# A change to a kernel

A Trainium2 kernel in Tile. Each change is traced through the code before it is run; then its result is given, and at the end why.

## The inputs

From the reference program:

~~~python
D_MODEL = 1024
BATCH = 1
SEQ = 2048
DEPTH = 2
DEC_BATCH = 8
DEC_SEQ = 1
PAST_LEN = 2048
PAGE_SIZE = 128
N_A_LAYERS = DEPTH // 2
N_B_LAYERS = DEPTH - N_A_LAYERS
E_A = D_MODEL
GROUP_CH = 16
N_GROUPS = E_A // GROUP_CH
P_STATE = 64
N_HEADS = 16
HEAD_DIM = D_MODEL // N_HEADS
E_B = N_HEADS * HEAD_DIM
Q_BLOCK = 128
SB_BIAS_INIT = -7.0
EPS = 1e-6
kernel_name = 'yoco_s5_stickbreak_decoder_step'
F32 = jnp.float32
~~~

The reference program's inputs, by name, type and shape:

~~~text
x_prompt: float32 [1, 2048, 1024]
x_sample: float32 [8, 1, 1024]
c_prompt: float32 [1, 1024]
c_sample: float32 [8, 1024]
state_ssm_re: float32 [1, 8, 64, 64]
state_ssm_im: float32 [1, 8, 64, 64]
cache_k: float32 [160, 128, 16, 64]
cache_v: float32 [160, 128, 16, 64]
page_table: int32 [8, 16]
g_pre_a: float32 [1, 1024]
g_post_a: float32 [1, 1024]
w_mod_a: float32 [1, 1024, 3072]
b_mod_a: float32 [1, 3072]
w_in_a: float32 [1, 1024, 2048]
lam_re: float32 [1, 64, 64]
lam_im: float32 [1, 64, 64]
log_dt: float32 [1, 64]
bmat_re: float32 [1, 64, 64, 16]
bmat_im: float32 [1, 64, 64, 16]
cmat_re: float32 [1, 64, 16, 64]
cmat_im: float32 [1, 64, 16, 64]
d_skip: float32 [1, 1024]
w_glu: float32 [1, 1024, 1024]
b_glu: float32 [1, 1024]
w_out_a: float32 [1, 1024, 1024]
g_kv: float32 [1024]
w_mod_kv: float32 [1024, 2048]
b_mod_kv: float32 [2048]
w_kv: float32 [1024, 2048]
g_pre_b: float32 [1, 1024]
g_post_b: float32 [1, 1024]
w_mod_b: float32 [1, 1024, 3072]
b_mod_b: float32 [1, 3072]
w_in_b: float32 [1, 1024, 2048]
sb_bias: float32 [1, 16]
w_out_b: float32 [1, 1024, 1024]
~~~

## The kernel

This version passes the check below. Parts that the changes do not touch are left out, as marked.

~~~python
from contextlib import ExitStack
import numpy as np
import concourse.bass as bass
import concourse.tile as tile
from concourse import mybir
FT = mybir.dt.float32
FR = mybir.dt.float32r
BF = mybir.dt.bfloat16
I32 = mybir.dt.int32
AF = mybir.ActivationFunctionType
OP = mybir.AluOpType
PSUM = bass.MemoryType.PSUM
DRAM = bass.MemoryType.DRAM
D = 1024
SEQ = 2048
NS = 8
NG = 64
GC = 16
PS = 64
NH = 16
HD = 64
NPG = 16
KT = 8
NGP = NG // 2
CH = 256
NC1 = SEQ + NS
EPS = 1e-6
# ... lines 28 to 33 stand in the diff
    def __init__(self, tc, ins, outs, scr):
        self.tc, self.nc, self.I, self.O, self.scr = tc, tc.nc, ins, outs, scr
    def mm(self, out, lhsT, rhs, start, stop):
        self.nc.tensor.matmul(out, lhsT, rhs, start=start, stop=stop, skip_group_check=True)
    def tr(self, out, in_):
        n = in_.shape[0]
        b = in_.start_partition()
        self.nc.tensor.transpose(out, in_, self.idf[b:b + n, b:b + n])
    def rsqrt(self, pool, ss, n, m, tag):
        nc = self.nc
        v = pool.tile([128, m], FT, tag=tag + "v", name="rsv")[:n]
        y = pool.tile([128, m], FT, tag=tag + "y", name="rsy")[:n]
        t = pool.tile([128, m], FT, tag=tag + "t", name="rst")[:n]
        nc.vector.tensor_scalar(v, ss, 1.0 / D, EPS, OP.mult, OP.add)
        nc.vector.tensor_scalar(y.bitcast(I32), v.bitcast(I32), -0.5, 1597463007.0, OP.mult, OP.add)
        for _ in range(3):
            nc.vector.scalar_tensor_tensor(t, y, -0.5, y, OP.mult, OP.mult)
            nc.vector.tensor_tensor(t, t, v, OP.mult)
            nc.vector.scalar_tensor_tensor(y, t, 1.5, y, OP.add, OP.mult)
        return y
    def pool(self, ctx, name, bufs=1, side="left"):
        return ctx.enter_context(self.tc.tile_pool(name=name, bufs=bufs, side=side, reuse_waits="tile"))
# ... lines 56 to 62 stand in the diff
                with tc.tile_pool(name="ps", bufs=2, space=PSUM) as self.ps:
                    self.nC = 2
                    self.consts()
                    self.rp = ctx.enter_context(tc.tile_pool(name="rp", bufs=3))
                    self.wr = {"w0": self.pool(ctx, "wr0")}
                    self.phase_a1()
                    self.wr["w1"] = self.pool(ctx, "wr1")
                    self.phase_a2(c)
                with tc.tile_pool(name="ps1", bufs=5, space=PSUM, reuse_waits="tile") as self.ps:
# ... lines 72 to 74 left out
            self.ps = ctx.enter_context(tc.tile_pool(name="ps2", bufs=2, space=PSUM, reuse_waits="tile"))
            self.phase_b2()
    def consts(self):
# ... lines 78 to 89 left out
        nc.vector.tensor_reduce(self.sel4, self.idf.rearrange("p (a b) -> p a b", a=4), axis=mybir.AxisListType.X, op=OP.add)
        self.idb = cp.tile([128, 128], BF, name="idb")
        nc.vector.tensor_copy(self.idb, self.idf)
        self.msk = cp.tile([128, 256], BF, name="msk")
        nc.vector.memset(self.msk, -1e30)
        nc.gpsimd.affine_select(out=self.msk, in_=self.msk, pattern=[[1, 256]], base=0, channel_multiplier=-1,
                                compare_op=OP.is_ge, fill=0.0)
        self.zero = cp.tile([128, 1], FT, name="zero")
        nc.vector.memset(self.zero, 0.0)
        self.one = cp.tile([128, 1], FT, name="one")
        nc.vector.memset(self.one, 1.0)
    def psA(self):
        return self.ps.tile([128, 512], FT, tag="A", name="psA")
    def psB(self):
        return self.ps.tile([128, 2, 512], FT, tag="B", name="psB")
# ... lines 105 to 111 stand in the diff
        o = 0
        self.vo = {}
        for n, k in (("b_mod_a", 24), ("b_mod_kv", 16), ("b_mod_b", 24), ("g_pre_a", 8), ("g_kv", 8),
                     ("g_pre_b", 8), ("b_glu", 8), ("g_post_a", 8), ("g_post_b", 8)):
            nc.gpsimd.dma_start(rows[o:o + k], dram(I[n], 0, [[128, k], [1, 128]]))
            self.vo[n] = o
            o += k
        p = self.psC()
        self.tr(p[:, :112], rows)
        self.vT = self.cp.tile([128, 112], FT, name="vT")
        nc.vector.tensor_copy(self.vT, p[:, :112])
    def silu_c(self, pool):
        nc, I = self.nc, self.I
# ... lines 125 to 130 left out
        nc.vector.scalar_tensor_tensor(sg, sg, 1.0, c, OP.add, OP.mult)
        p = self.psC()
        self.tr(p[:, :72], sg)
        self.cT = self.cp.tile([128, KT, 32], FT, name="cT")
        nc.vector.memset(self.cT, 0.0)
        nc.vector.tensor_copy(self.cT[:, :, 0:9], p[:, :72].rearrange("p (n k) -> p k n", k=KT))
    def mod_wide(self, pool, w, c0, width, kparts):
        nc = self.nc
        ncols = w.shape[-1]
        p = self.psA()[:, :width]
        step = KT // kparts
        for q in range(kparts):
            wt = pool.tile([128, step, width], FT, tag="mw", name="mw", bufs=4)
            nc.sync.dma_start(wt, dram(w, q * step * 128 * ncols + c0, [[ncols, 128], [128 * ncols, step], [1, width]]))
            for s in range(step):
                k = q * step + s
                g = k % 4
                self.mm(p[32 * g:32 * g + 32, :], self.cT[:, k, :], wt[:, s, :], k < 4, k >= 4)
        m = pool.tile([128, width], FT, tag="msb", name="msb")
        nc.scalar.activation(m, p, AF.Copy)
        nf = width // 128
        p = self.psC()
        for f in range(nf):
            self.mm(p[:, f * 9:(f + 1) * 9], m[:, f * 128:(f + 1) * 128], self.sel[:, 0:9], True, True)
        return p[:, :9 * nf].rearrange("p (f n) -> p f n", n=9)
    def mod_finish(self, p, dst, f0, nf, b_mod, g, one):
        nc = self.nc
        d = dst[:, f0:f0 + nf, :]
# ... lines 159 to 165 left out
    def mods_later(self, pool, todo):
        nc = self.nc
        jobs = [(j, f) for j in todo for f in range(KT)]
        def load(j, f):
            w, c0 = j[0], j[1]
# ... lines 171 to 177 left out
        def finish(m, j, f):
            p = self.psC()[:, :9]
            self.mm(p, m, self.sel[:, 0:9], True, True)
            w, c0, dst, b, g, one, gd = j
# ... lines 182 to 186 left out
                r = self.rp.tile([128, 512], FT, tag="wraw", name="mrow")[:9]
# ... lines 188 to 190 left out
        late = None
        for i, (j, f) in enumerate(jobs):
# ... lines 193 to 203 left out
            late = (m, j, f)
# ... lines 205 to 207 left out
    def s5_params(self, pool, pool2):
        nc, I, cp = self.nc, self.I, self.cp
        V = nc.vector
# ... lines 211 to 274 left out
        for cc in (-1 / 5040, 1 / 120, -1 / 6):
# ... lines 276 to 278 left out
        for cc in (1 / 40320, -1 / 720, 1 / 24, -0.5):
# ... lines 280 to 294 left out
        W = t((128, 2, NGP))
# ... lines 296 to 401 left out
    def kpad_zero(self, pool):
        nc = self.nc
        zz = pool.tile([128, 112], FT, name="zz")
# ... lines 405 to 407 left out
    def s5_prep(self, gp):
        nc, sp = self.nc, self.sp
        V, G = nc.vector, nc.gpsimd
# ... lines 411 to 415 left out
        B = P[:, 18:50].rearrange("p (r c) -> p r c", r=2)
# ... lines 417 to 426 left out
        x1, x2 = tile_([128, 2, 16, 16], "A", 2), tile_([128, 2, 16, 16], "B", 2)
# ... lines 428 to 442 left out
    def s5_mats(self, gp, P, EP, tab, F9):
        nc, sp = self.nc, self.sp
        V, G = nc.vector, nc.gpsimd
# ... lines 446 to 454 left out
        kt = tile_([64, 128], "kt")
# ... lines 456 to 465 left out
    def s5_first(self, gp, P, wE, T, tab, F9):
        nc, sp = self.nc, self.sp
        V, G = nc.vector, nc.gpsimd
# ... lines 469 to 472 left out
        us = dram(self.uS, gp * 2 * 128, [[8, 16], [128, 2], [1, 8]])
# ... lines 474 to 506 left out
    def s5_second(self, gp, T, U, F9, S):
        nc, sp = self.nc, self.sp
# ... lines 509 to 518 left out
    def s5_states(self, pool):
        nc, O = self.nc, self.O
# ... lines 521 to 554 left out
            raw = self.rp.tile([128, 4, width], FT, tag="wraw", name="wraw")
# ... lines 556 to 567 left out
    def x_block(self, xp, xr, cb):
        nc, I = self.nc, self.I
        xt = []
        ss = xp.tile([128, 4], FT, tag="ss", name="ss", bufs=2)
        for i in range(4):
# ... lines 573 to 575 left out
            jk = xp.tile([128, D], BF, tag="h", name="jk", bufs=2)
            nc.scalar.activation(jk, x, AF.Square, accum_out=ss[:, i:i + 1])
            xt.append(x)
        rs = self.rsqrt(xp, ss, 128, 4, "rs")
# ... lines 580 to 599 left out
    def phase_a1(self):
        nc, tc, I, cp = self.nc, self.tc, self.I, self.cp
        self.W = {}
# ... lines 603 to 606 left out
        self.x1 = self.scr("x1", [NC1, D])
        self.gD = self.scr("gD", [2, 9, D])
        with ExitStack() as c1:
# ... lines 610 to 617 left out
            W = lambda slot: self.split_w(wp, I["w_in_a"], 2 * D, slot * 128, 128)
# ... lines 619 to 663 left out
        for c0, n in (((0, 512),) if cb < 3 else ((0, 256), (256, 264))):
# ... lines 665 to 680 left out
    def linears(self, wp, ep, w):
        I = self.I
        W = lambda slot: self.split_w(wp, I["w_in_a"], 2 * D, slot * 128, 128)
        for half in range(2):
# ... lines 685 to 697 left out
        for _ in units:
            pass
    def s5_units(self):
        a = self.s5_mats(*self.s5_prep(0))
        prev = None
        for gp in range(NGP):
# ... lines 704 to 708 left out
            prev = cur
# ... lines 710 to 714 left out
        I, o = self.I, self.vo
# ... lines 716 to 718 left out
        for half in range(2):
# ... lines 720 to 728 left out
        for _ in mods:
            pass
    def sample_cols(self, pool, xs, sc, sh, hhi, hlo, cols, extra=None):
        nc = self.nc
        ss = pool.tile([8, 1], FT, tag="sss", name="sss")
        nc.scalar.activation(self.rp.tile([128, D], BF, tag="wraw", name="jk")[:8], xs, AF.Square, accum_out=ss)
        rs = self.rsqrt(pool, ss, 8, 1, "rss")
        nc.vector.tensor_scalar(xs, xs, rs, None, OP.mult)
        p = self.psC()
        for k in range(KT):
            self.tr(p[:, k * 8:(k + 1) * 8], xs[:, k * 128:(k + 1) * 128])
        pv = p[:, :64].rearrange("p (k s) -> p k s", s=8)
        for s_, b_, hi, lo in ([(sc, sh, hhi, hlo)] + ([extra] if extra else [])):
            t = pool.tile([128, KT, 8], FT, tag="sct", name="sct")
            nc.vector.tensor_mul(t, pv, s_[:, :, 1:9])
            nc.vector.tensor_add(t, t, b_[:, :, 1:9])
            nc.vector.tensor_copy(hi[:, :, cols], t)
            nc.vector.tensor_sub(lo[:, :, cols], t, hi[:, :, cols].bitcast(FT))
    def slots(self, slot):
        return [f"{slot}{g}{k}" for k in range(KT) for g in "hl"]
    def stage_w(self, slot, w, ncols, c0):
        nc = self.nc
        his, los = [], []
        for k in range(KT):
            his.append(self.wr[slot].tile([128, D], FR, tag=f"{slot}h{k}", name=f"{slot}h{k}"))
            los.append(self.wr[slot].tile([128, D], FR, tag=f"{slot}l{k}", name=f"{slot}l{k}"))
        self.W[slot] = his, los
        def load():
            for k in range(KT):
                for a in range(2):
                    raw = self.rp.tile([128, 512], FT, tag="wraw", name="wraw")
                    nc.sync.dma_start(raw, dram(w, k * 128 * ncols + c0 + a * 512, [[ncols, 128], [1, 512]]))
                    s = slice(a * 512, a * 512 + 512)
                    nc.scalar.activation(his[k][:, s], raw, AF.Copy)
                    nc.vector.tensor_sub(los[k][:, s], raw, his[k][:, s].bitcast(FT))
                    yield
        return load()
    def load_w(self, *a):
        for _ in self.stage_w(*a):
            pass
    def fm_r(self, out, whi, wlo, c, hhi, hlo):
        n = 3 * KT
        i = 0
        for k in range(KT):
            for a, b in ((whi, hhi), (whi, hlo), (wlo, hhi)):
                self.mm(out, a[k][:, c], b[:, k], i == 0, i == n - 1)
                i += 1
    def tm_r(self, out, M, hhi, hlo, cols, whi, wlo):
        n = 3 * KT
        i = 0
        for k in range(KT):
            for a, b in ((hhi, whi), (hhi, wlo), (hlo, whi)):
# ... lines 781 to 805 stand in the diff
    def phase_a2(self, outer):
        nc, tc, I = self.nc, self.tc, self.I
        with ExitStack() as c2:
            xp = self.pool(c2, "a2x", side="right")
            yp = self.pool(c2, "a2y", side="right")
            c3 = c2.enter_context(ExitStack())
            gp = self.pool(c3, "a2g", side="right")
            rp = self.pool(c3, "a2r", side="right")
# ... lines 814 to 816 left out
            mods = self.mods_later(rp, [
# ... lines 818 to 821 left out
                (wb, 2 * D, self.mg[1], o["b_mod_b"] + 16, o["g_post_b"], 0.0, self.gD[1])])
            Ga = xp.tile([128, D], FT, name="Ga")
            nc.sync.dma_start(Ga, dram(self.gD, 0, [[0, 128], [1, D]]))
            bg = self.vo["b_glu"]
            def gate_in(H, jj):
                n = 264 if (H, jj) == (0, 0) else 256
                hi = gp.tile([128, KT, 264], FR, tag="ghi", name="ghi")
                lo = gp.tile([128, KT, 264], FR, tag="glo", name="glo")
                ts = []
                for k in range(KT):
# ... lines 832 to 835 left out
                    ts.append(t)
# ... lines 837 to 839 left out
            self.load_w("w1", I["w_out_a"], D, 0)
            for c, (H, jj) in enumerate(todo):
                n = 264 if c == 0 else 256
                yhi = yp.tile([128, KT, 264], FR, tag="yhi", name="yhi")
                ylo = yp.tile([128, KT, 264], FR, tag="ylo", name="ylo")
                hi, lo, ts = g
                for f in range(KT):
                    z = yp.tile([128, 264], FT, tag="z", name="z", bufs=2)
                    self.load_cols(z, self.zT, f, H, jj)
                    p = self.psA()[:, :n]
                    self.fm_r(p, *self.W["w0"], slice(f * 128, f * 128 + 128), hi[:, :, :n], lo[:, :, :n])
# ... lines 851 to 867 left out
                for q in range(2):
                    off = (H * 1024 + 2 * jj + q) * D
                    rows = [[8 * D, 128], [1, D]]
# ... lines 871 to 889 left out
    def norm_rows(self, t):
        nc, xp = self.nc, self.xp
        xt = []
        ss = xp.tile([128, 2], FT, tag="ss", name="ss")
# ... lines 894 to 896 left out
            nc.scalar.activation(self.rp.tile([128, D], BF, tag="wraw", name="jk"), x, AF.Square, accum_out=ss[:, i:i + 1])
            xt.append(x)
        rs = self.rsqrt(xp, ss, 128, 2, "rs")
# ... lines 900 to 907 left out
    def norm_cols(self, t, xt, mods, keep=None, kept=False):
        nc, xp, hp = self.nc, self.xp, self.hp
# ... lines 910 to 934 left out
    def phase_b1(self):
        nc, tc, I, O = self.nc, self.tc, self.I, self.O
        self.kT = self.scr("kT", [NH, 2 * HD, SEQ])
        self.qT = self.scr("qT", [NH // 2, HD, 4, SEQ])
        self.qs = self.scr("qs", [NS, D])
        self.zbT = self.scr("zbT", [D, NC1])
        self.xnT = self.scr("xnT", [D, SEQ])
        with ExitStack() as c:
            hp1 = self.pool(c, "b1h1", side="right")
            op = self.pool(c, "b1o", 2, side="right")
            sp = self.pool(c, "b1s", side="right")
# ... lines 946 to 982 left out
            late = []
            def k_block(f, t, n, h):
# ... lines 985 to 993 left out
                if late:
                    k_rows(*late.pop())
                late.append((f, t, kf))
            def v_block(i, t, h):
                M = 128 if i < 2 else 8
                p = [self.psA(), self.psA()]
                self.tm_r(p, M, *h, slice(i * 128, i * 128 + M), *self.W["w1"])
                for a in range(2):
                    v = op.tile([128, 512], FT, tag="v", name="v")[:M]
                    nc.scalar.activation(v, p[a][:M], AF.Copy)
                    dst = dram(O["p_v"], (t * 256 + i * 128) * D + a * 512, [[D, 128], [1, 512]]) if i < 2 else \
                        dram(O["s_v"], a * 512, [[D, 8], [1, 512]])
                    nc.sync.dma_start(dst, v)
            def sample_rows(dst):
                for half in range(2):
                    ps = self.psC()
                    for fi in range(4):
                        self.tr(ps[:8, fi * 128:fi * 128 + 128], scol[:, half * 4 + fi])
                    qo = op.tile([128, 512], FT, tag="v", name="qo")
                    nc.scalar.activation(qo[:8], ps[:8], AF.Copy)
                    nc.sync.dma_start(dram(dst, half * 512, [[D, 8], [1, 512]]), qo[:8])
            scol = hp1.tile([128, KT, 8], FT, name="scol")
            steps = [(ps, t) for ps in range(2) for t in range(8)]
            mods = (self.mb, self.mkv)
            h = self.h0
            self.load_w("w1", I["w_in_b"], 2 * D, D)
            total = 8 * 2 * NPG + 6
            done = [0, 0]
            def more():
                done[0] += 1
                while done[1] < total * done[0] // (13 * 16):
                    done[1] += 1
                    next(units, None)
            for s, (ps, t) in enumerate(steps):
                n = 264 if t == 1 else 256
                nxt = steps[s + 1] if s + 1 < 16 else None
                cols = iter(())
                for f in range(KT):
                    next(cols, None)
                    (k_block if ps else q_block)(f, t, n, h)
                    if s > 1:
                        more()
                    if f == 0 and nxt:
                        xt = self.norm_again(nxt[1]) if nxt[0] and nxt[1] else self.norm_rows(nxt[1])
                    if f == (2 if ps else 3) and nxt:
                        cols, *nh = self.norm_cols(nxt[1], xt, mods[nxt[0]], None if nxt[0] else op, nxt[0] and nxt[1])
# ... lines 1040 to 1047 stand in the diff
                    self.load_w("w0", I["w_kv"], 2 * D, 0)
                if ps == 0:
                    for f in range(KT):
                        next(cols, None)
                        z_block(f, t, n, h)
                        if s > 1:
                            more()
                else:
                    for i in range(3 if t == 1 else 2):
                        for _ in range(4):
                            if s > 1:
                                more()
                        for _ in range(2):
                            next(cols, None)
                        v_block(i, t, h)
                for _ in cols:
                    pass
                if nxt:
                    h = nh
                if (ps, t) == (0, 7):
                    self.load_w("w1", I["w_kv"], 2 * D, D)
            for _ in units:
                pass
    def sample_setup(self):
        nc, I, cp = self.nc, self.I, self.cp
# ... lines 1073 to 1076 left out
        self.sbias = cp.tile([128, NH], FT, name="sbias")
        nc.sync.dma_start(self.sbias, dram(I["sb_bias"], 0, [[0, 128], [1, NH]]))
        self.scolb = cp.tile([128, 1], FT, name="scolb")
        nc.sync.dma_start(self.scolb, dram(I["sb_bias"], 0, [[0, 8], [1, 16], [1, 1]]))
        self.wsD = self.scr("wsD", [NS, 128, NPG * NH])
    def page(self, dst, cache, s, pg, c0, width):
# ... lines 1083 to 1085 left out
        if len(self.page_dmas) >= 8:
            info = mybir.DependencyInfo(mybir.DependencyClass.NoSync, mybir.DependencyReason.SCHED_ONLY)
            for i in ld:
                self.tc.add_manual_dep(i.ins, self.page_dmas[-8], info, reason="registers")
        d = nc.sync.dma_start(dst, cache[bass.ds(r, 1)].rearrange("a p h d -> (a p) (h d)")[:, c0:c0 + width])
        self.page_dmas.append(d.ins.name)
    def sample_keys(self, sp):
        nc, I = self.nc, self.I
# ... lines 1094 to 1109 left out
        for _ in chain:
            yield
    def sample_weights(self, sp, s, zs):
# ... lines 1113 to 1135 left out
        for a in range(2):
            self.mm(p[:, a:a + 1], E[:, a * 8:a * 8 + 8].rearrange("p g h -> p (g h)"), self.one[:1], True, True)
        Ec = sp.tile([128, 2], FT, tag="Ec", name="Ec")
# ... lines 1139 to 1141 left out
        yield
# ... lines 1143 to 1145 left out
        ws = sp.tile([128, NPG, NH], FT, tag="zs", name="ws", bufs=2)
        nc.scalar.activation(ws.rearrange("p g h -> p (g h)"), p[:, :256], AF.Copy)
        nc.sync.dma_start(self.wsD[s], ws.rearrange("p g h -> p (g h)"))
        yield
    def sample_vals(self, sp):
        nc, I = self.nc, self.I
        for r in range(2):
            W = sp.tile([128, 4, NPG * NH + 16], FT, tag="W", name="W")
            nc.gpsimd.memset(W[:, :, NPG * NH:], 0.0)
            nc.sync.dma_start(W[:, :, :NPG * NH], dram(self.wsD, r * 4 * 128 * 256, [[256, 128], [128 * 256, 4], [1, 256]]))
            for half in range(2):
                zb = sp.tile([128, 4, 4], FT, tag="zbs", name="zbs")
                nc.sync.dma_start(zb, dram(self.zbT, half * 512 * NC1 + SEQ + r * 4, [[NC1, 128], [128 * NC1, 4], [1, 4]]))
                p = self.psA()
                for pg in range(NPG):
                    vps = []
                    for s in range(4):
                        vp = sp.tile([128, 512], FT, tag="vp", name="vp", bufs=8)
                        self.page(vp, I["cache_v"], r * 4 + s, pg, half * 512, 512)
                        vps.append(vp)
                    for s in range(4):
                        self.mm(p[s * 32:s * 32 + 32], W[:, s, pg * 16:pg * 16 + 32], vps[s], pg == 0, pg == NPG - 1)
                    yield
                m = self.rp.tile([128, 8, HD], FT, tag="wraw", name="m")
                nc.vector.tensor_mul(m, p.rearrange("p (h d) -> p h d", h=8),
                                     self.sel[:, half * 8:half * 8 + 8, None].to_broadcast([128, 8, HD]))
                mf = m.rearrange("p h d -> p (h d)")
                p = self.psC()
                for k in range(4):
                    self.mm(p[:, k * 4:k * 4 + 4], mf[:, k * 128:k * 128 + 128], self.sel4, True, True)
                ys = sp.tile([128, 2, 16], FR, tag="ys", name="ys")
                nc.vector.tensor_mul(zb, zb, p[:, :16].rearrange("p (k s) -> p k s", k=4))
                zf = zb.rearrange("p k s -> p (k s)")
                nc.vector.tensor_copy(ys[:, 0], zf)
                nc.vector.tensor_sub(ys[:, 1], zf, ys[:, 0].bitcast(FT))
                for i in range(2):
# ... lines 1182 to 1199 stand in the diff
        for b in range(2):
            self.nc.sync.dma_start(t[b * HD:b * HD + HD].bitcast(FT),
# ... lines 1202 to 1247 stand in the diff
                    last = diag and b + w == n
                    z = self.psZ()[:, :w]
                    self.mm(z, qq[:, q], x[:, b:b + w], True, False)
                    self.mm(z, ql[:, q], x[:, b:b + w], False, not last)
# ... lines 1252 to 1270 stand in the diff
                    wT[h] = ap.tile([128, 8, 256], FT, tag="wT", name="wT", bufs=3)
                for a in ((0, 1) if par is None else (par,)):
                    nn = n - 128 if par is None and a == 0 else n
                    so = 512 * a if par is None else 0
                    for b in range(0, nn // 128, 4):
                        nb = min(4, nn // 128 - b)
                        p = self.psC()
                        for i in range(nb):
                            self.tr(p[:, i * 128:i * 128 + 128], s[:, so + (b + i) * 128:so + (b + i) * 128 + 128])
                        nc.scalar.activation(wT[h][:, b:b + nb, a * 128:a * 128 + 128],
                                             p[:, :nb * 128].rearrange("p (b q) -> p b q", b=nb), AF.Copy)
                if late:
                    late.pop()()
                if par != 0 and h % 2:
                    wt = wT[h - 1], wT[h]
                    late.append(lambda: vals(u, wt))
# ... lines 1287 to 1380 stand in the diff
        'b_mod_kv', 'w_kv', 'g_pre_b', 'g_post_b', 'w_mod_b', 'b_mod_b', 'w_in_b', 'sb_bias', 'w_out_b']
_OUTS = [('y_prompt', (1, SEQ, D)), ('y_sample', (NS, 1, D)), ('p_ssm_re', (1, 1, NG, PS)),
         ('p_ssm_im', (1, 1, NG, PS)), ('p_k', (1, SEQ, NH, HD)), ('p_v', (1, SEQ, NH, HD)),
         ('s_ssm_re', (1, NS, NG, PS)), ('s_ssm_im', (1, NS, NG, PS)), ('s_k', (NS, 1, NH, HD)),
         ('s_v', (NS, 1, NH, HD))]
def kernel(**inputs):
    import concourse.bacc as _bacc
    from concourse.bass_utils import run_bass_kernel_spmd as _run
    nc = _bacc.Bacc("TRN2", target_bir_lowering=False, num_devices=1)
    arrays, ins, outs = {}, {}, {}
    for name in _INS:
        a = np.ascontiguousarray(inputs[name])
        arrays[f"in_{name}"] = a
        ins[name] = nc.dram_tensor(f"in_{name}", a.shape, mybir.dt.from_np(a.dtype), kind="ExternalInput").ap()
    for name, shape in _OUTS:
        outs[name] = nc.dram_tensor(f"out_{name}", shape, FT, kind="ExternalOutput").ap()
    with tile.TileContext(nc) as tc:
        def scr(name, shape, dt=FT):
            return tc.dram_tile(shape, dt, name=name)
        Kern(tc, ins, outs, scr).run()
    r = _run(nc, [arrays], core_ids=[0])
    return tuple(r.results[0][f"out_{name}"] for name, _ in _OUTS)
~~~

## The check

Each version is built for the chip and then run in the instruction-level simulator with its race detector on. The run must end, and the outputs must be finite and agree with the reference within bounds. A version can fail by a data race, a semaphore race, a deadlock, NaN or inf, wrong values, a read of memory that it has not written, or a refusal by the build. The simulator fills memory that was never written with NaN and refuses most reads of bytes that still belong to an earlier tile. Tile gives a tile its slot at its first write; tiles of one tag take their slots in the order in which the code first writes them, while other ready work may be reordered; a deadlock over slots is found when the kernel is built.

## Change 1, to the kernel above

~~~diff
--- before.py
+++ after.py
@@ -28,6 +28,8 @@
 PW = 196
 HS = 4
 LAG = 3
+GROUPS = ((3, 2), (7, 6), (5, 4), (1,), (0,))
+OUT_STEPS = 15
 def dram(ap, offset, dims):
     return bass.AP(tensor=ap.tensor, offset=ap.offset + offset, ap=[list(d) for d in dims])
 class Kern:
@@ -56,7 +58,6 @@
     def run(self):
         with ExitStack() as ctx:
             tc = self.tc
-            self.turn = 1
             self.turns, self.X, self.V, self.Q = {}, {}, {}, {}
             self.cp = ctx.enter_context(tc.tile_pool(name="cp", bufs=1))
             with ExitStack() as c:
@@ -105,7 +106,7 @@
     def psC(self):
         return self.ps.tile([128, 512], FT, tag="C", name="psC", bufs=self.nC)
     def psZ(self):
-        return self.ps.tile([128, 512], FT, tag="Z", name="psZ", bufs=3)
+        return self.ps.tile([128, 512], FT, tag="Z", name="psZ", bufs=2)
     def vectors(self, pool):
         nc, I = self.nc, self.I
         rows = pool.tile([112, 128], FT, name="vrows")
@@ -781,25 +782,21 @@
                 for h in range(2):
                     self.mm(out[h][:M], a[:, k, cols], b[k][:, h * 512:h * 512 + 512], i == 0, i == n - 1)
                 i += 1
-    def out_proj(self, xpool, M, yhi, ylo, cols, whi, wlo, x, G, dst, two=False):
+    def out_proj(self, xpool, M, yhi, ylo, cols, whi, wlo, x, G, dst):
         x = x[:M]
         nc = self.nc
-        self.turn ^= 1
-        if not two:
-            p = self.psB()
-            p = [p[:, 0], p[:, 1]]
-        else:
-            p = [self.psZ(), self.psZ()] if self.turn else [self.psA(), self.psA()]
+        p = self.psB()
+        p = [p[:, 0], p[:, 1]]
         self.tm_r(p, M, yhi, ylo, cols, whi, wlo)
         ss = xpool.tile([128, 2], FT, tag="ss", name="ss")[:M]
         for h in range(2):
-            jk = (self.rp.tile([128, 512], BF, tag="wraw", name="jk") if two else xpool.tile([128, 512], BF, tag="jk", name="jk"))[:M]
+            jk = xpool.tile([128, 512], BF, tag="jk", name="jk")[:M]
             nc.scalar.activation(jk, p[h][:M], AF.Square, accum_out=ss[:, h:h + 1])
         nc.vector.tensor_add(ss[:, 0:1], ss[:, 0:1], ss[:, 1:2])
         rs = self.rsqrt(xpool, ss[:, 0:1], M, 1, "rs")
         for h in range(2):
             c = slice(h * 512, h * 512 + 512)
-            xo = self.rp.tile([128, 512], FT, tag="wraw", name="xo")[:M] if two else xpool.tile([128, 512], FT, tag="xo", name="xo")[:M]
+            xo = xpool.tile([128, 512], FT, tag="xo", name="xo")[:M]
             nc.vector.scalar_tensor_tensor(xo, p[h][:M], rs, G[:M, c], OP.mult, OP.mult)
             (nc.vector if h else nc.gpsimd).tensor_add(x[:, c], x[:, c], xo)
         nc.sync.dma_start(dst, x)
@@ -1040,8 +1037,10 @@
                 if late:
                     k_rows(*late.pop())
                 if s == 15:
-                    self.load_x(0, 0)
-                    self.load_q(0, 0)
+                    self.load_x(0, 0, 1024)
+                    self.load_v(0, 0, 1024)
+                    self.load_q(0, GROUPS[0][0])
+                    self.load_q(0, GROUPS[0][1])
                 if t == 1:
                     sample_rows(O["s_k"] if ps else self.qs)
                 if (ps, t) == (0, 7):
@@ -1182,18 +1181,20 @@
                     nc.sync.dma_start(dram(self.yT, i * D * NC1 + half * 512 * NC1 + SEQ + r * 4, [[NC1, 128], [128 * NC1, 4], [1, 4]]),
                                       ys[:, i].bitcast(FT).rearrange("p (k s) -> p k s", k=4))
     def rot(self, kind, shape, dt=FR):
-        first, n = {"X": (0, 6), "V": (6, 3), "Q": (9, 2), "s": (11, 4), "y": (15, 1), "o": (0, 9)}[kind]
+        first, n = {"X": (0, 6), "V": (6, 3), "Q": (9, 2), "s": (11, 4), "y": (15, 1), "o": (0, 4)}[kind]
         i = self.turns.get(kind, 0)
         self.turns[kind] = i + 1
         return self.wr["w0"].tile(shape, dt, tag=self.slots("w0")[first + i % n], name=kind)
-    def load_x(self, hp, half):
-        nc = self.nc
+    def load_x(self, hp, half, width):
         for h in (2 * hp, 2 * hp + 1):
             t = self.rot("X", [128, 1024])
-            nc.sync.dma_start(t.bitcast(FT), dram(self.kT, h * 128 * SEQ + half * 1024, [[SEQ, 128], [1, 1024]]))
+            self.nc.sync.dma_start(t[:, :width].bitcast(FT),
+                                   dram(self.kT, h * 128 * SEQ + half * 1024, [[SEQ, 128], [1, width]]))
             self.X[h, half] = t
+    def load_v(self, hp, half, width):
         t = self.rot("V", [128, 8, 128], FT)
-        nc.sync.dma_start(t, dram(self.O["p_v"], half * 1024 * D + hp * 128, [[D, 128], [128 * D, 8], [1, 128]]))
+        self.nc.sync.dma_start(t[:, :width // 128], dram(self.O["p_v"], half * 1024 * D + hp * 128,
+                                                         [[D, 128], [128 * D, width // 128], [1, 128]]))
         self.V[hp, half] = t
     def load_q(self, hp, m):
         t = self.rot("Q", [128, 4, 256])
@@ -1202,46 +1203,51 @@
                                    dram(self.qT, hp * HD * 4 * SEQ + m * 256, [[4 * SEQ, HD], [SEQ, 4], [1, 256]]))
         for a in range(2):
             self.Q[2 * hp + a, m] = (t[:, a], t[:, 2 + a])
+    def plan_b2(self):
+        us, jobs, qs, starts = [], [], {}, []
+        for g in GROUPS:
+            starts.append(len(us))
+            for hp in range(NH // 2):
+                for half in ((1, 0) if g[0] >= 4 else (0,)):
+                    i0 = len(us)
+                    for m in g:
+                        for h in (2 * hp, 2 * hp + 1):
+                            for par in ((None,) if half == m // 4 and m % 4 < 2 else range(2)):
+                                qs.setdefault((hp, m), [len(us), 0])[1] = len(us)
+                                us.append((hp, m, half, h, par, min((2 * m + (par is None or par) + 1) * 128 - half * 1024, 1024)))
+                    jobs.append((hp, half, max(u[5] for u in us[i0:]), i0, len(us) - 1))
+        return us, jobs, list(qs.items()), starts
     def phase_b2(self):
         nc, tc, I, O = self.nc, self.tc, self.I, self.O
         self.yT = self.scr("yT", [2, D, NC1])
+        X, V, Q = self.X, self.V, self.Q
+        us, jobs, qs, starts = self.plan_b2()
+        NU = len(us)
         with ExitStack() as c:
             rows = self.pool(c, "b3r", side="right")
             ap = self.pool(c, "b2a", side="right")
             c2 = c.enter_context(ExitStack())
             sp = self.pool(c2, "b2s", side="right")
-            samples = self.sample_vals(sp)
-            wload = self.stage_w("w1", I["w_out_b"], D, 0)
-            X, V, Q = self.X, self.V, self.Q
-            def front(u):
+            def score(u):
                 hp, m, half, h, par, n = u
                 qq, ql = Q[h, m]
                 x = X[h, half]
                 s = self.rot("s", [128, 1024], FT)
-                cc = ap.tile([128, 1028], FT, tag="cc", name="cc", bufs=LAG + 2)
+                cc = ap.tile([128, 1028], FT, tag="cc", name="cc", bufs=3)
                 bias = self.sbias[:, h:h + 1]
                 if par is None:
                     for a in range(2):
                         q = slice(a * 128, a * 128 + 128)
                         L = n if a else n - 128
-                        z = self.psZ()
-                        zz = z[:, :n]
+                        zz = self.psZ()[:, :n]
                         self.mm(zz, qq[:, q], x[:, :n], True, False)
                         self.mm(zz, ql[:, q], x[:, :n], False, False)
                         self.mm(zz[:, L - 128:n], self.idb, self.msk[:, :n - L + 128], False, True)
                         nc.scalar.activation(s[:, a * 512:a * 512 + n], zz, AF.Sigmoid, scale=0.125, bias=bias)
                     N = 2 * n + 2
-                    v3 = lambda t, o: t[:, :N].rearrange("p (a n) -> p a n", a=2)[:, :, o:o + n]
-                    s3 = s.rearrange("p (a n) -> p a n", a=2)[:, :, :n]
                     nc.gpsimd.memset(cc[:, n:N:n + 1], 1.0)
-                    nc.gpsimd.tensor_scalar(v3(cc, 0), s3, -1.0, 1.0, OP.mult, OP.add)
-                    for a in range(2):
-                        rev = cc[:, a * (n + 1):a * (n + 1) + n][:, ::-1]
-                        nc.vector.tensor_tensor_scan(rev, rev, zero.to_broadcast([128, n]), 1.0, OP.mult, OP.add)
-                    nc.vector.tensor_mul(s3, s3, v3(cc, 1))
-                    for a in range(2):
-                        carry[h, a] = cc[:, a * (n + 1):a * (n + 1) + 1]
-                    return s
+                    nc.gpsimd.tensor_scalar(v3(cc, n, 0), s3(s, n), -1.0, 1.0, OP.mult, OP.add)
+                    return s, cc
                 diag = half * 1024 + n == (2 * m + par + 1) * 128
                 q = slice(par * 128, par * 128 + 128)
                 for b, w in {640: ((0, 384), (384, 256))}.get(n, [(b, min(512, n - b)) for b in range(0, n, 512)]):
@@ -1252,19 +1258,37 @@
                     if last:
                         self.mm(z[:, w - 128:w], self.idb, self.msk[:, :128], False, True)
                     nc.scalar.activation(s[:, b:b + w], z, AF.Sigmoid, scale=0.125, bias=bias)
+                nc.gpsimd.memset(cc[:, n:n + 1], 1.0)
                 nc.gpsimd.tensor_scalar(cc[:, :n], s[:, :n], -1.0, 1.0, OP.mult, OP.add)
-                if diag:
-                    nc.gpsimd.memset(cc[:, n:n + 1], 1.0)
-                    init = 1.0
-                else:
-                    prev = carry[h, par]
-                    nc.vector.tensor_copy(cc[:, n:n + 1], prev)
-                    init = prev
-                rev = cc[:, 0:n][:, ::-1]
-                nc.vector.tensor_tensor_scan(rev, rev, zero.to_broadcast([128, n]), init, OP.mult, OP.add)
-                nc.vector.tensor_mul(s[:, :n], s[:, :n], cc[:, 1:n + 1])
-                carry[h, par] = cc[:, 0:1]
-                return s
+                return s, cc
+            s3 = lambda s, n: s.rearrange("p (a n) -> p a n", a=2)[:, :, :n]
+            v3 = lambda t, n, o: t[:, :2 * n + 2].rearrange("p (a n) -> p a n", a=2)[:, :, o:o + n]
+            def weigh(u, s, cc):
+                hp, m, half, h, par, n = u
+                own = n - n // 128 * 3 // 8 * 128
+                if par is None:
+                    for a in range(2):
+                        rev = cc[:, a * (n + 1):a * (n + 1) + n][:, ::-1]
+                        nc.vector.tensor_tensor_scan(rev, rev, zero.to_broadcast([128, n]), 1.0, OP.mult, OP.add)
+                    w, v = s3(s, n), v3(cc, n, 1)
+                    if half:
+                        for a in range(2):
+                            carry[h, m, a] = ap.tile([128, 1], FT, tag="car", name="car", bufs=12)
+                            nc.vector.tensor_copy(carry[h, m, a], cc[:, a * (n + 1):a * (n + 1) + 1])
+                    nc.vector.tensor_mul(w[:, :, :own], w[:, :, :own], v[:, :, :own])
+                    if own < n:
+                        nc.gpsimd.tensor_mul(w[:, :, own:], w[:, :, own:], v[:, :, own:])
+                    return
+                first = half or m < 4
+                rev = cc[:, 0:n + 1][:, ::-1]
+                nc.vector.tensor_tensor_scan(rev, rev, zero.to_broadcast([128, n + 1]),
+                                             1.0 if first else carry.pop((h, m, par)), OP.mult, OP.add)
+                if half:
+                    carry[h, m, par] = ap.tile([128, 1], FT, tag="car", name="car", bufs=12)
+                    nc.vector.tensor_copy(carry[h, m, par], cc[:, 0:1])
+                nc.vector.tensor_mul(s[:, :own], s[:, :own], cc[:, 1:own + 1])
+                if own < n:
+                    nc.gpsimd.tensor_mul(s[:, own:n], s[:, own:n], cc[:, own + 1:n + 1])
             def back(u, s):
                 hp, m, half, h, par, n = u
                 if not par:
@@ -1287,94 +1311,171 @@
             def vals(u, wt):
                 hp, m, half, h, par, n = u
                 top = m >= 4 and half == 0
-                if not top:
-                    o_[0] = self.psA()
-                o = o_[0]
+                new = not top and (hp, m // 2) not in o_
+                if (hp, m // 2) not in o_:
+                    o_.clear()
+                    o_[hp, m // 2] = self.ps.tile([128, 512], FT, tag="O", name="psO", bufs=1)
+                c1 = m % 2 * 256
+                o = o_[hp, m // 2][:, c1:c1 + 256]
                 v = V[hp, half]
                 nk = n // 128
                 for kt in range(nk):
                     c0 = 128 if kt == nk - 1 and (half or m < 4) else 0
                     for g in range(2):
-                        self.mm(o[g * 64:g * 64 + 64, c0:256], v[:, kt, g * 64:g * 64 + 64], wt[g][:, kt, c0:256],
-                                kt == 0 and not top, half == 0 and kt == nk - 1)
+                        self.mm(o[g * 64:g * 64 + 64, c0:], v[:, kt, g * 64:g * 64 + 64], wt[g][:, kt, c0:],
+                                kt == 0 and new, half == 0 and kt == nk - 1)
                 if half == 0:
                     y = self.rot("y", [128, 4, 256])[:, 0:2]
-                    zb = rows.tile([128, 256], FT, tag="zb", name="zb", bufs=2)
-                    nc.sync.dma_start(zb, self.zbT[hp * 128:hp * 128 + 128, m * 256:m * 256 + 256])
-                    nc.vector.tensor_mul(zb, zb, o[:, :256])
+                    zb = zbs.pop((hp, m))
+                    nc.vector.tensor_mul(zb, zb, o)
                     nc.scalar.activation(y[:, 0], zb, AF.Copy)
-                    nc.vector.tensor_sub(y[:, 1], zb, y[:, 0].bitcast(FT))
-                    nc.sync.dma_start(dram(self.yT, hp * 128 * NC1 + m * 256, [[NC1, 128], [D * NC1, 2], [1, 256]]), y.bitcast(FT))
-            zero = self.ps.tile([128, 512], FT, tag="O", name="zero", bufs=1)[:, 0:1]
+                    rest.append(lambda: gated(hp, m, zb, y))
+            def gated(hp, m, zb, y):
+                nc.vector.tensor_sub(y[:, 1], zb, y[:, 0].bitcast(FT))
+                nc.sync.dma_start(dram(self.yT, hp * 128 * NC1 + m * 256, [[NC1, 128], [D * NC1, 2], [1, 256]]), y.bitcast(FT))
+            def loads(i):
+                while nx[0] < len(jobs):
+                    hp, half, width, first, last = jobs[nx[0]]
+                    if nx[0] >= 3 and jobs[nx[0] - 3][4] >= i or first > i + 24:
+                        break
+                    nx[0] += 1
+                    self.load_x(hp, half, width)
+                while nq[0] < len(qs):
+                    (hp, m), (first, last) = qs[nq[0]]
+                    if nq[0] >= 2 and qs[nq[0] - 2][1][1] >= i or first > i + 16:
+                        break
+                    nq[0] += 1
+                    self.load_q(hp, m)
+                while nv[0] < len(jobs):
+                    hp, half, width, first, last = jobs[nv[0]]
+                    if nv[0] >= 3 and jobs[nv[0] - 3][4] + LAG + 2 >= i or first > i + 20:
+                        break
+                    nv[0] += 1
+                    self.load_v(hp, half, width)
+            def flush(*gens):
+                for g in gens:
+                    for _ in g:
+                        pass
+            zero = self.ps.tile([128, 512], FT, tag="zero", name="zero", bufs=1)[:, 0:1]
             nc.vector.memset(zero, 0.0)
-            carry, wT, o_, late = {}, {}, [None], []
-            us = []
-            for hp in range(NH // 2):
-                for m in range(8):
-                    for half in ((1, 0) if m >= 4 else (0,)):
-                        for h in (2 * hp, 2 * hp + 1):
-                            for par in ((None,) if half == m // 4 and m % 4 < 2 else range(2)):
-                                us.append((hp, m, half, h, par, min((2 * m + (par is None or par) + 1) * 128 - half * 1024, 1024)))
-            pend = []
-            NU = len(us) // 8
+            carry, wT, o_, late, zbs, rest = {}, {}, {}, [], {}, []
+            nx, nv, nq = [1], [1], [2]
+            samples = self.sample_vals(sp)
+            wload = self.stage_w("w1", I["w_out_b"], D, 0)
+            first = {v[0]: k for k, v in qs}
+            pend, scored = [], None
+            ready, outs, left = [], iter(()), 0
+            gi = -1
+            sw = starts[2]
             for i, u in enumerate(us):
                 hp, m, half, h, par, n = u
-                if i % NU == 0:
-                    self.load_x(hp, 1)
-                if i % NU == 28 and hp < 7:
-                    self.load_x(hp + 1, 0)
-                if not par and h % 2 == 0 and half == (1 if m >= 4 else 0) and (hp, m) != (7, 7):
-                    self.load_q(*((hp, m + 1) if m < 7 else (hp + 1, 0)))
-                pend.append((u, front(u)))
+                if i in starts:
+                    gi += 1
+                    if gi >= 2:
+                        left = sum(v[5] * (2 if v[4] is None else 1) for v, k in zip(us, range(NU))
+                                   if starts[gi] <= k < (starts + [NU])[gi + 1])
+                if i in first:
+                    t = zbs[first[i]] = rows.tile([128, 256], FT, tag="zb", name="zb", bufs=4)
+                    nc.sync.dma_start(t, self.zbT[hp * 128:hp * 128 + 128, m * 256:m * 256 + 256])
+                s, cc = score(u)
+                pend.append((u, s))
+                loads(i + 1)
+                if scored:
+                    weigh(*scored)
+                scored = u, s, cc
+                if rest:
+                    rest.pop()()
+                if gi < 2:
+                    if i * 64 // (sw - 8) < (i + 1) * 64 // (sw - 8):
+                        next(samples, None)
+                    if i % 8 == 5:
+                        next(wload, None)
+                    if i == sw - 1:
+                        flush(samples, wload)
+                        c2.close()
+                        xp = self.pool(c, "b3x", side="right")
+                        self.Gb = xp.tile([128, D], FT, name="Gb")
+                        nc.sync.dma_start(self.Gb, dram(self.gD, 9 * D, [[0, 128], [1, D]]))
+                        tiles = [16] + [2 * mm + a for mm in GROUPS[0] for a in range(2)]
+                        outs, steps = self.out_tiles(rows, xp, tiles), OUT_STEPS * len(tiles)
+                else:
+                    if i == starts[gi] + 8:
+                        t = [2 * mm + a for mm in GROUPS[gi - 1] for a in range(2)]
+                        tiles.extend(t)
+                        steps += OUT_STEPS * len(t)
+                    cols = n * (2 if par is None else 1)
+                    k = -(-steps * cols // left)
+                    left -= cols
+                    for _ in range(min(k, steps)):
+                        next(outs, None)
+                        steps -= 1
                 if len(pend) > LAG:
                     back(*pend.pop(0))
-                if (i + 1) * 13 // 60 > i * 13 // 60:
-                    next(samples, None)
-                if i % 16 == 5:
-                    next(wload, None)
-                if i % 40 == 20 and hp == 7:
-                    for g in (samples, wload):
-                        for _ in g:
-                            pass
-                    c2.close()
-                    xp = self.pool(c, "b3x", side="right")
-                    self.turns["o"] = 2
-                    ins = [self.out_rows(xp, 0)]
-            self.out_tile(rows, xp, 0, *ins.pop())
+            weigh(*scored)
             for x in pend:
                 back(*x)
             late.pop()()
-            ins.append(self.out_rows(xp, 1))
-            for i in range(1, 16):
-                if i < 15:
-                    ins.append(self.out_rows(xp, i + 1))
-                if i == 8:
-                    self.out_samples(rows, xp)
-                self.out_tile(rows, xp, i, *ins.pop(0))
-    def out_rows(self, xp, i):
+            for x in rest:
+                x()
+            tiles.extend(2 * GROUPS[-1][0] + a for a in range(2))
+            tiles.append(None)
+            flush(outs)
+    def out_tiles(self, rows, xp, tiles):
+        late = None
+        while True:
+            if not tiles:
+                yield
+                continue
+            t = tiles.pop(0)
+            if t is None:
+                break
+            M = 128 if t < 16 else 8
+            y = [xp.tile([128, KT, M], FR, tag=f"o{a}{M}", name=f"o{a}{M}") for a in range(2)]
+            for a in range(2):
+                self.nc.sync.dma_start(y[a].bitcast(FT), dram(self.yT, a * D * NC1 + t * 128, [[NC1, 128], [128 * NC1, KT], [1, M]]))
+            x = xp.tile([128, D], FT, tag="x", name="x", bufs=2)[:M]
+            self.nc.sync.dma_start(x, self.x1[t * 128:t * 128 + M])
+            G = self.Gb
+            if M == 8:
+                G = xp.tile([128, D], FT, tag="x", name="x", bufs=2)
+                self.nc.sync.dma_start(G[:8], self.gD[1, 1:9])
+            yield
+            if late:
+                next(late)
+            yield
+            if late:
+                next(late, None)
+            yield
+            p = [self.psA(), self.psA()]
+            whi, wlo = self.W["w1"]
+            i = 0
+            for k in range(KT):
+                for a, b in ((0, whi), (0, wlo), (1, whi)):
+                    for h in range(2):
+                        self.mm(p[h][:M], y[a][:, k], b[k][:, h * 512:h * 512 + 512], i < 2, i >= 46)
+                        i += 1
+                    if i % 4 == 0 and i < 48:
+                        yield
+            late = self.out_end(rows, t, M, p, x, G)
+            yield
+        for _ in late:
+            pass
+    def out_end(self, rows, t, M, p, x, G):
         nc = self.nc
-        if i == 0:
-            self.Gb = xp.tile([128, D], FT, name="Gb")
-            nc.sync.dma_start(self.Gb, dram(self.gD, 9 * D, [[0, 128], [1, D]]))
-        y = [self.rot("o", [128, KT, 128]) for _ in range(2)]
-        for a in range(2):
-            nc.sync.dma_start(y[a].bitcast(FT), dram(self.yT, a * D * NC1 + i * 128, [[NC1, 128], [128 * NC1, KT], [1, 128]]))
-        x = xp.tile([128, D], FT, tag="x", name="x", bufs=2)
-        nc.sync.dma_start(x, self.x1[i * 128:i * 128 + 128])
-        return y, x
-    def out_tile(self, rows, xp, i, y, x):
-        self.out_proj(rows, 128, y[0], y[1], slice(0, 128), *self.W["w1"], x, self.Gb,
-                      dram(self.O["y_prompt"], i * 128 * D, [[D, 128], [1, D]]), True)
-    def out_samples(self, rows, xp):
-        nc = self.nc
-        y = self.rot("y", [128, 2, KT, 8])
-        for a in range(2):
-            nc.sync.dma_start(y[:, a].bitcast(FT), dram(self.yT, a * D * NC1 + SEQ, [[NC1, 128], [128 * NC1, KT], [1, 8]]))
-        t = [self.rot("Q", [128, D], FT) for _ in range(2)]
-        nc.sync.dma_start(t[0][:8], self.gD[1, 1:9])
-        nc.sync.dma_start(t[1][:8], self.x1[SEQ:NC1])
-        self.out_proj(rows, 8, y[:, 0], y[:, 1], slice(0, 8), *self.W["w1"], t[1], t[0],
-                      dram(self.O["y_sample"], 0, [[D, 8], [1, D]]), True)
+        dst = dram(self.O["y_prompt"], t * 128 * D, [[D, 128], [1, D]]) if M == 128 else dram(self.O["y_sample"], 0, [[D, 8], [1, D]])
+        ss = rows.tile([128, 2], FT, tag="ss", name="ss")[:M]
+        for h in range(2):
+            jk = self.rp.tile([128, 512], BF, tag="wraw", name="jk")[:M]
+            nc.scalar.activation(jk, p[h][:M], AF.Square, accum_out=ss[:, h:h + 1])
+        yield
+        nc.vector.tensor_add(ss[:, 0:1], ss[:, 0:1], ss[:, 1:2])
+        rs = self.rsqrt(rows, ss[:, 0:1], M, 1, "rs")
+        for h in range(2):
+            c = slice(h * 512, h * 512 + 512)
+            xo = self.rp.tile([128, 512], FT, tag="wraw", name="xo")[:M]
+            nc.vector.scalar_tensor_tensor(xo, p[h][:M], rs, G[:M, c], OP.mult, OP.mult)
+            nc.gpsimd.tensor_add(x[:, c], x[:, c], xo)
+        nc.sync.dma_start(dst, x)
 _INS = ['x_prompt', 'x_sample', 'c_prompt', 'c_sample', 'state_ssm_re', 'state_ssm_im', 'cache_k', 'cache_v',
         'page_table', 'g_pre_a', 'g_post_a', 'w_mod_a', 'b_mod_a', 'w_in_a', 'lam_re', 'lam_im', 'log_dt',
         'bmat_re', 'bmat_im', 'cmat_re', 'cmat_im', 'd_skip', 'w_glu', 'b_glu', 'w_out_a', 'g_kv', 'w_mod_kv',
~~~

### Trace

1. Hunks in order.
 - Constants: `GROUPS` and `OUT_STEPS` are added; `self.turn` goes.
 - `psZ`: 3 to 2 banks.
 - `out_proj` loses `two`.
 - In phase_b1, `load_x`, `load_v` and two `load_q` calls run at s == 15.
 - `rot("o")` shrinks; `load_x` and `load_v` split and take a width.
 - `plan_b2` reorders the units.
 - phase_b2: `front` splits into `score`/`weigh`, with tags "cc" (3) and "car" (12).
 - `vals`: one "O" bank shared by two m, `zbs`, deferred `gated`; `loads` replaces fixed prefetches.
 - A "zero" bank; `out_tiles`/`out_end` replace the tail, in pool b3x.

2. PSUM in ps2. Before: A 2, Z 3, O 1, plus C. Now: A 2, Z 2, O 1, zero 1, plus C. The sum is unchanged, so with nC = 2 both are 8. The lines that may set nC there are left out, but the equal total settles space.

3. Plan by hand. Group (3,2): 8 units per hp, 64 in all. Group (7,6): 16 per hp, 128. Group (5,4): half 1 gives 4 (par None), half 0 gives 8, so 96. Groups (1,) and (0,): 16 each. starts = 0, 64, 192, 288, 304; NU = 320; sw = 192.

4. X: does a load overwrite a live tile, or come late? Six slots hold three jobs. At step i `loads(i + 1)` follows `score(u)`; job j loads only if jobs[j-3] has last ≤ i, so its readers are already in the code. It must exist by score(first). For 2-unit jobs, last of j-3 is first-5, so it loads in time. Job 0, width 1024, is loaded in phase_b1, and nx starts at 1. Widths are the maximum n of the job, so `x[:, :n]` reads written columns.

5. V: vals for unit L runs inside back(L+1), at step L+4. The guard `+ LAG + 2 >= i` with i = s+1 allows loading only from s = L+5. For 2-unit jobs that is step first, while the first vals needs it at first+5. Keys (hp, half) recur at least eight jobs apart, so the dictionary entry is the right tile. At s == 15 the load reads p_v rows 0..1023, whose v_block stores were for t 0..3; t is 7 there.

6. Q: two slots, m = 3 and 2 preloaded, nq = 2. In group (7,6), (hp,7) spans offsets 0..11 and (hp,6) 4..15; next hp needs them at 16 and 20. In (5,4) the lasts are 7 and 11, and needs are 12 and 14. All fit.

7. "s" has 4 slots: at step i tiles i-3..i live, and back(i-3) closes step i. "cc" has 3: score(i) and weigh(i-1) need two. Carries: 8 per hp, written in half 1 and popped in half 0 under (h, m, par); par None stores `carry[h, m, a]`, which the half-0 pars pop. Tile 13 reuses slot 1 after its pop.

8. Scan over n+1: cc[n] is 1.0, so the first output equals init, and cc[0] ends as the full product. That equals the old init plus copy. For par None, columns n and 2n+1 are memset; n ≤ 512 gives N ≤ 1026 of 1028. Split: n = 1024 gives own = 640; n = 256 gives own = 256 and no GpSimd part. GpSimd touches only SBUF (s, cc). The DVE scan has a single PSUM input, `zero`.

9. Shared O bank: does the second m lose or add to stale data? Group (7,6): m = 7 half 1 starts at kt 0 with `new`, clearing the bits of the whole bank on the two quadrants of each g. m = 6 has no start: its columns 0..255 have clear bits, so they are overwritten, then accumulate. The Trainium skill's PSUM page gives this idiom: first_mm on the first matmul issued there only, groups on disjoint columns. In half 0 both are top and add. In (3,2), m = 3 is read out before m = 2 writes the other columns; accesses to the same tile's bank are serialised by dependencies. For (1,) and (0,), the key (hp,0) differs between successive hp, and from (7,0) to (0,0) `o_` has been replaced.

10. Unwritten wT? For half 1 or m < 4 the last kt lacks queries 0..127, and `c0 = 128` skips them. For top units both pars have n = 1024. Nothing unwritten is read.

11. zb: 4 slots. In group (1,) one is allocated every two steps, and gated finishes at first+6; the fifth comes at first+8. Group (7,6): at most three live.

12. y has one slot while gated is deferred. In the loop `rest.pop()()` runs one step later, before the next vals. In the tail, vals(315), vals(317) and vals(319) run before their gated calls. Is that a slot cycle? The activation into y317 waits for y315's release, which needs only gated(315): zb315, DVE and a DMA. Nothing in that chain needs y317 or its successors, so it is ready work that can go ahead. The same holds from y317 to y319.

13. out_tiles yields: 3 + 11 (i = 4..44) + 1 = 15, matching OUT_STEPS. Each p pair is drained by `next(late)` twice before the next psA pair. The last matmuls are i = 46, 47, both stops.

14. Tag "x" has 2 slots: tile 16 takes both (x and G), then the load for tile 6 precedes out_end(16) in the code. Its slot waits for out_end(16), which needs psA, ss, wraw, rsqrt tiles and the store. None waits on tile 6's x, so there is again an order but no cycle. From tile 7 on, two live at once suffice.

15. Are yT columns written before they are read in code? Group g's last vals is at starts+3 and gated at starts+4; the list is extended at starts+8. Group 0 was finished long before 191. Samples are flushed before tile 16 is queued at column 2048. The last group is appended after the tail `rest` loop. All eight m are covered, plus samples.

16. Generators: 64 sample yields spread over 184 steps, and 16 weight yields over 24 chances; both are flushed at i = 191 before `c2.close()`. `left` stays positive before each division.

17. Space: sp held about 4352 + 16384 + 64 + 128 = 20928 bytes; xp is 4096 + 8192 + 8192 + 512 = 20992, while cc shrinks by 8256 and zb grows by 2048. Net, it is lower.

18. No fault is found. The riskiest new accesses are the bank shared by two m, closed by `kt == 0 and new`, and the x and y tiles whose first write precedes the previous reader in code, closed by the acyclic release chains of steps 12 and 14. If something fails, a slot deadlock there is likeliest. A pass is forecast.

Verdict before the run: it passes the check (chance of passing: 80 in 100).

### Result

The version passed the check. It also gave the right result on a Trainium2 chip.

## Why change 1 passed

A near version produced NaN or inf:

~~~text
NonfiniteError: yT_24043 has 32768 nan elements, 25%
~~~

From that version to this one:

~~~diff
--- before.py
+++ after.py
@@ -1312,4 +1312,5 @@
                 hp, m, half, h, par, n = u
                 top = m >= 4 and half == 0
+                new = not top and (hp, m // 2) not in o_
                 if (hp, m // 2) not in o_:
                     o_.clear()
@@ -1323,5 +1324,5 @@
                     for g in range(2):
                         self.mm(o[g * 64:g * 64 + 64, c0:], v[:, kt, g * 64:g * 64 + 64], wt[g][:, kt, c0:],
-                                kt == 0 and not top, half == 0 and kt == nk - 1)
+                                kt == 0 and new, half == 0 and kt == nk - 1)
                 if half == 0:
                     y = self.rot("y", [128, 4, 256])[:, 0:2]
@@ -1415,11 +1416,18 @@
                 back(*x)
             late.pop()()
-            rest.pop()()
+            for x in rest:
+                x()
             tiles.extend(2 * GROUPS[-1][0] + a for a in range(2))
+            tiles.append(None)
             flush(outs)
     def out_tiles(self, rows, xp, tiles):
         late = None
-        while tiles:
+        while True:
+            if not tiles:
+                yield
+                continue
             t = tiles.pop(0)
+            if t is None:
+                break
             M = 128 if t < 16 else 8
             y = [xp.tile([128, KT, M], FR, tag=f"o{a}{M}", name=f"o{a}{M}") for a in range(2)]
~~~

The fragile place is the end of the unit loop. `vals` now defers the `y[:, 1]` subtraction and the one yT store, which carries both planes of `y`, through `rest.append`, and `rest.pop()()` runs once per step. `vals` for unit 315 runs in the loop's last `back`, after that step's pop. Units 317 and 319 follow after the loop, so three closures wait in `rest`. `for x in rest: x()` runs all three before the last two column tiles are queued.

The near version had a single `rest.pop()()` there, which runs only the closure of unit 319. In the last group each hp has two units from 304, so units 315 and 317 are hp 5 and hp 6. Their stores for m = 0 were never issued. A load in `out_tiles` of a full tile reads 128 × 8 × 128 = 131072 elements of yT. Two missing hp of eight are 128 × 2 × 128 = 32768, exactly 25%, as the message says; memory never written holds NaN in the simulator.

The deciding rule comes from the code and the message: every deferred store must be issued in the code before the load that reads it.

The trace in hindsight. The forecast was right. Steps 12 and 15 decided it: step 12 found three deferred calls pending, and step 15 placed the last tiles "after the tail `rest` loop". Step 18 ranked the y tiles of this place among the riskiest, but for a slot deadlock, not for a store that is never issued.

Step 12 is false in "In the tail, vals(315)": unit 315's `vals` runs inside the loop, in `back` of unit 316 at step 319. The three pending calls stand.

The run settles the doubts over slot cycles in "y" and "x" in steps 12 and 14, since the build gave a program. It also settles step 2, whose C banks rested on left-out lines.

To carry over. When a change defers stores into a list drained one per loop step, count how many entries are still pending after the loop, and check that the tail issues all of them before the first load of those bytes.
